# Two-layer trunk: mLSTM mixer, differential attention, MLPs and RMS norms

A Trainium2 kernel in raw Bass, and a series of changes to it. Each change is traced through the code, then its result is given.

The residual stream is held in `h`, spilled to `hspill` and reloaded for each output product, while the kernel runs an mLSTM layer of `MH` = 4 heads, a differential attention layer of `AH` = 8 heads, an MLP after each, and a final norm. Weight panels are loaded into two slots of `w_raw` and split into `w_hi` and `w_lo`; the tensor engine accumulates products into the two halves of `dps`, and the vector engine evacuates them. For each attention head the tensor engine writes the scores of two maps into `aps`, the vector engine takes row maxima, the scalar engine writes exponentials into `ee`, and `combine` merges the maps before the product with `vtok`. `Feed` weaves the projection steps of later heads between these stages. Each engine runs its own program, and counted semaphores order them; dependent vector steps are linked through `dve_chain`.

## The inputs

The reference program's inputs, by name, type and shape:

~~~text
x: float32 [1, 1024, 1024]
ln_mix: float32 [2, 1024]
ln_mlp: float32 [2, 1024]
w_up: float32 [2, 1024, 4096]
w_down: float32 [2, 4096, 1024]
ln_f: float32 [1024]
mlstm_w_in: float32 [1, 1024, 3080]
mlstm_b_gate: float32 [1, 8]
mlstm_norm: float32 [1, 1024]
mlstm_w_out: float32 [1, 1024, 1024]
diff_w_in: float32 [1, 1024, 3072]
diff_lam: float32 [1, 4, 64]
diff_norm: float32 [1, 128]
diff_w_out: float32 [1, 1024, 1024]
ssd_w_in: float32 [0, 1024, 6176]
ssd_conv_w: float32 [0, 4, 4096]
ssd_conv_b: float32 [0, 4096]
ssd_dt_bias: float32 [0, 32]
ssd_A_log: float32 [0, 32]
ssd_D: float32 [0, 32]
ssd_norm: float32 [0, 2048]
ssd_w_out: float32 [0, 2048, 1024]
~~~

## The kernel

This version passes the check below. Parts that the changes do not touch are left out, as marked.

~~~python
import math
import concourse.bass as bass
from concourse import mybir
from contextlib import ExitStack
import numpy as np
D = 1024
S = 1024
P = 128
NT = D // P
HALF = S // 2
NB = S // P
DFF = 4 * D
MH = 4
MV = D // MH
MQ = MV // 2
AH = 8
EPS = 1e-6
CAP = 15.0
NEG = -1e30
BATCHES = [-(-(m + 1) // 3) for m in range(NB)]
BEFORE = [sum(BATCHES[:m]) for m in range(NB)]
BATCH = sum(BATCHES)
RSQRT_LINKS = 9
FEED_AT = [(4, 0, 0), (2, 3, 2), (2, 2, 2), (1, 2, 2), (1, 2, 2), (0, 2, 1), (1, 2, 1), (1, 2, 1),
           (1, 4, 2)]
FEED = 3 * 16
assert sum(map(sum, FEED_AT[:NB])) < 40
SWAP_AT = [1, 3]
MAP = [slice(0, 64), slice(64, 128)]
LAM_INIT = 0.8 - 0.6 * math.exp(-0.3 * 1)
def rope_constants():
    dh = D // (2 * AH)
    inv = (np.float32(10000.0) ** (-np.arange(0, dh, 2, dtype=np.float32) / np.float32(dh))).astype(np.float32)
    ang = np.arange(S, dtype=np.float32)[None, :] * inv[:, None]
    c, s = np.cos(ang), np.sin(ang)
    return (np.concatenate([c, c, c, c], 0).astype(np.float32),
            np.concatenate([-s, s, -s, s], 0).astype(np.float32))
class Chain:
    def __init__(self, engine, sem):
        self.engine, self.sem, self.base, self.n = engine, sem, 0, 0
    def link(self, ins):
        ins.then_inc(self.sem, 1)
        self.n += 1
        self.engine.wait_ge(self.sem, self.base + self.n)
    def turn(self, start, index, per):
        self.base, self.n = start + index * per, 0
    def straight(self, start):
        self.base, self.n = start, 0
class Feed:
    def __init__(self, do, total):
        self.do, self.total, self.at = do, total, 0
    def __call__(self, n):
        end = min(self.at + n, self.total)
        self.do(self.at, end)
        self.at = end
def trunk(nc, x, ln_mix, ln_mlp, w_up, w_down, ln_f, m_w_in, m_b, m_norm, m_w_out,
          a_w_in, a_lam, a_norm, a_w_out, cos_t, sin_t, out):
    f32, f32r, i32 = mybir.dt.float32, mybir.dt.float32r, mybir.dt.int32
    ALU, ACT, AX = mybir.AluOpType, mybir.ActivationFunctionType, mybir.AxisListType
    ds = bass.ds
    G_GATE = 0
    G_MIX = [1, 1 + 24 + 8 + 64]
    G_OUT = [g + 24 for g in G_MIX]
    G_MLP = [g + 8 for g in G_OUT]
    LATE = [MV // P, 1]
    EARLY = [NT - n for n in LATE]
    HID_OUT = [0, 2 * LATE[0] + 64]
    HID_MLP = [n + 2 * late for n, late in zip(HID_OUT, LATE)]
    hspill = nc.dram_tensor("hspill", [P, NT, S], f32, kind="Internal").ap()
    with ExitStack() as ctx:
        def sem(name):
            return ctx.enter_context(nc.semaphore(name))
        def sb(name, shape, dt=f32, stack=ctx):
            return stack.enter_context(nc.sbuf_tensor(name, shape, dt))
        h = sb("h", [P, NT, S])
        rstd_bc = sb("rstd_bc", [P, 2, HALF])
        acc = sb("acc", [P, 2, HALF])
        relu = sb("relu", [P, 2, HALF])
        sq = sb("sq", [P, 2, HALF])
        ident = sb("ident", [P, P])
        ones = sb("ones", [P, P])
        mask_sl = sb("mask_sl", [P, P])
        mask_qk = sb("mask_qk", [P, 3, P], f32r)
        ident_r = sb("ident_r", [P, P], f32r)
        gains = sb("gains", [P, 6 * NT + 1])
        again = sb("again", [P, 1])
        gbias = sb("gbias", [36, 2])
        small = sb("small", [P, 12, NB])
        rstd = sb("rstd", [P, NB])
        cols = sb("cols", [P, 3, NB, MH])
        lam = sb("lam", [P, 4, 64])
        lamc = sb("lamc", [P, 4])
        mst = sb("mst", [MH, NB + 1])
# ... lines 94 to 122 left out
        MIX_IN = [one, two]
        MLP_IN, MLP_HID = [two, one], [one, two]
        NORM_TO = [one, two, two, one]
        def flat(t):
            return t.rearrange("p a b -> p (a b)")
        sc, rowsel, rows = sq, relu, flat(acc[:, :, :])
        mv_cur, mk_cur, mq_cur = m_cur[:, 0:2], m_cur[:, 2], m_cur[:, 3]
        kw, em, pm, qs = (cb[:, 2 * j:2 * j + 2] for j in range(4))
        selrow = flat(cb[:, :, :])
        mask_raw = selrow[:, 0:3 * P].rearrange("p (a b) -> p a b", b=P)
        hnf = flat(hn[:, :, :])
        g_z = flat(rowsel[:, :, :])
        g_ti, g_tf, g_ex = (flat(sc[q:q + MH]) for q in (0, 32, 64))
        g_nlf, g_afloor, g_akey, g_astate = (flat(nm[q:q + MH]) for q in (0, 32, 64, 96))
        g_li, g_nb = hnf[0:MH, 0:S], hnf[0:MH, S:2 * S]
        g_m = m_cur[0:MH, 0]
        g_out = m_cur[:, 1]
        gain = gains[:, 0:5 * NT].rearrange("p (e t) -> p e t", t=NT)
        ROW = [0, 2, 1, 3, 4]
# ... lines 142 to 145 left out
        dps = ctx.enter_context(nc.psum_tensor("dps", [P, 2, HALF], f32))
        aps = ctx.enter_context(nc.psum_tensor("aps", [P, 4, HALF], f32))
        mps = ctx.enter_context(nc.psum_tensor("mps", [P, 2, HALF], f32))
# ... lines 149 to 154 left out
        w_split = sem("w_split")
        const_ok = sem("const_ok")
        half_done = sem("half_done")
        evac = sem("evac")
# ... lines 159 to 190 left out
        def _(sp):
            def load_panel(g, slot, src):
                if g is not None:
                    sp.wait_ge(w_split, g - 2)
                sp.dma_start(w_raw[:, slot], src).then_inc(w_ld[slot], 16)
            def tiles(w, col):
                return w[:, ds(col, P)].rearrange("(t p) n -> p t n", p=P)
            x_v = x[0].rearrange("(n p) d -> p n d", p=P)
            def load_x(start, end):
                for d in range(start, end):
                    sp.dma_start(x_tok[:, :, d * P:(d + 1) * P],
                                 x_v[:, :, d * P:(d + 1) * P]).then_inc(x_ld[d], 16)
# ... lines 203 to 207 left out
            gcol0 = 2 * MH * MQ + 2 * D
            sp.wait_ge(const_ok, 1)
            for j in range(2):
                sp.dma_start(w_raw[:, 0, :, 32 * j:32 * j + MH],
# ... lines 212 to 215 left out
            def mixer_loads(layer):
                def six(i, first=False):
                    g = G_MIX[layer] + 6 * i
                    for p in range(6):
# ... lines 220 to 274 left out
            for n in range(NB):
                sp.wait_ge(f_out, 2 * n + 2)
                sp.dma_start(out_v[:, n], fout[:, n]).then_inc(out_st, 16)
            sp.wait_ge(out_st, 16 * NB)
        @block.gpsimd
        def _(pool):
            nc.gpsimd.memset(w_raw[:, 0], 0.0).then_inc(const_ok, 1)
            nc.gpsimd.memset(ident[:, :], 0.0).then_inc(pool_chain, 1)
            nc.gpsimd.memset(mask_sl[:, :], 0.0).then_inc(pool_chain, 1)
            nc.gpsimd.memset(mask_raw, 0.0).then_inc(pool_chain, 1)
            nc.gpsimd.memset(ones[:, :], 1.0).then_inc(pool_chain, 1)
            pool.wait_ge(pool_chain, 4)
            nc.gpsimd.affine_select(out=ident[:, :], in_=ident[:, :], compare_op=ALU.not_equal,
                                    fill=1.0, base=0, pattern=[[-1, P]],
                                    channel_multiplier=1).then_inc(const_ok, 1)
            nc.gpsimd.affine_select(out=mask_sl[:, :], in_=mask_sl[:, :], compare_op=ALU.is_ge,
                                    fill=NEG, base=0, pattern=[[1, P]],
                                    channel_multiplier=-1).then_inc(const_ok, 1)
            nc.gpsimd.affine_select(out=mask_raw[:, 1], in_=mask_raw[:, 1], compare_op=ALU.is_ge,
                                    fill=NEG, base=0, pattern=[[-1, P]],
                                    channel_multiplier=1).then_inc(const_ok, 1)
            def split(g, slot, use, first=False):
                pool.wait_ge(w_ld[slot], 16 * use)
                if not first:
                    pool.wait_ge(half_done, 2 * (g - 1))
                nc.gpsimd.tensor_tensor(w_hi[:, slot], w_raw[:, slot],
                                        ones[:, :].unsqueeze(1).broadcast_to([P, NT, P]),
                                        ALU.mult).then_inc(pool_chain, 1)
                pool.wait_ge(pool_chain, 4 + g)
                nc.gpsimd.tensor_tensor(w_lo[:, slot], w_raw[:, slot], w_hi[:, slot].bitcast(f32),
                                        ALU.subtract).then_inc(w_split, 1)
            split(1, 1, 1, first=True)
            for n in range(2, 2 * NT):
                pool.wait_ge(emit_hi, n + 1)
                if n >= 4:
                    pool.wait_ge(x_added, n - 3)
                nc.gpsimd.tensor_tensor(acc[:, n % 2], acc[:, n % 2], sq[:, n % 2], ALU.add).then_inc(x_added, 1)
            split(2, 0, 1)
            def pairs(start, end):
                with pool.Fori(0, (end - start) // 2) as i:
                    split(start + 2 * i, 1, i + (start + 1) // 2)
                    split(start + 1 + 2 * i, 0, i + (start + 1) // 2)
# ... lines 317 to 330 left out
            def rotate(hd, j):
                x, partner = a_next[:, j], swap[:, j]
                pool.wait_ge(swapped[j], 64 * hd + 64)
                nc.gpsimd.tensor_tensor(partner, partner, sinb[:, :], ALU.mult).then_inc(pool_rot, 1)
                nc.gpsimd.tensor_tensor(x, x, cosb[:, :], ALU.mult).then_inc(pool_rot, 1)
                pool.wait_ge(pool_rot, 4 * hd + 2 * j + 2)
                nc.gpsimd.tensor_tensor(x, x, partner, ALU.add).then_inc(rot_ready, 1)
            def attention_head(i, a, more=True):
                g = 3 * (a + 1) + G_MIX[1]
                for p in range(3):
                    if p < 2:
                        rotate(2 * i + a, p)
                    if more:
                        split(g + p + 6 * i, (g + p) % 2, (g + p + 1) // 2 + 3 * i)
# ... lines 345 to 362 left out
        def _(pe):
# ... lines 364 to 392 left out
            def sum_squares(e):
                pe.wait_ge(act_ready, 16 * (e + 1))
                if e == 0:
                    pe.wait_ge(x_added, 2 * (NT - 1))
                for j in range(NB):
                    last = nc.tensor.matmul(mps[:, 0, j:j + 1], acc[:, j // 4, (j % 4) * P:(j % 4 + 1) * P],
                                            ones[:, 0:1], start=True, stop=True)
                last.then_inc(ss_done, 1)
            def broadcast_rstd(e):
                pe.wait_ge(rstd_ready, e + 1)
                for j in range(NB):
                    last = nc.tensor.matmul(aps[:, j // 4, (j % 4) * P:(j % 4 + 1) * P],
                                            rstd[:, j:j + 1].broadcast_to([P, P]), ident[:, :],
                                            start=True, stop=True)
                last.then_inc(bc_done, 1)
            def first_panel(g, e):
                half_panel(g, g % 2, 0, *NORM_TO[e], act_ready, 16 * e)
                sum_squares(e)
                half_panel(g, g % 2, 1, *NORM_TO[e], act_ready, 16 * e,
                           hook=lambda: broadcast_rstd(e))
            def panels(g, slot0, n, hi, lo, ready=None, base=0, skip=0):
                for p in range(skip, n):
                    for half in range(2):
                        half_panel(g + p, (slot0 + p) % 2, half, hi, lo,
                                   ready if p == 0 else None, base)
            def mlp(layer):
                g0, e = G_MLP[layer], 2 * layer + 1
                s0 = g0 % 2
                A, H = MLP_IN[layer], MLP_HID[layer]
# ... lines 422 to 425 left out
                def down(c):
                    g = g0 + 16 * c + 8
                    panels(g, s0, 2, *H, ready=hid_ready, base=HID_MLP[layer] + 16 * c)
                    with pe.Fori(1, 4) as i:
                        panels(g + 2 * i, s0, 2, *H)
# ... lines 431 to 435 left out
            def out_tile(layer, half, k):
                g, slot, (hi, lo) = G_OUT[layer], G_OUT[layer] % 2, MIX_IN[layer]
                rh, rl = hi[:, k, half * HALF:(half + 1) * HALF], lo[:, k, half * HALF:(half + 1) * HALF]
                nc.tensor.matmul(dps[:, half], w_hi[:, slot, k], rh, start=(k == 0), stop=False)
                nc.tensor.matmul(dps[:, half], w_lo[:, slot, k], rh, start=False, stop=False)
                return nc.tensor.matmul(dps[:, half], w_hi[:, slot, k], rl, start=False, stop=(k == NT - 1))
            def early_tile(layer, k):
                if 0 <= k < EARLY[layer]:
                    if k == 0:
                        pe.wait_ge(w_split, G_OUT[layer])
                        pe.wait_ge(evac, 2 * G_OUT[layer])
                    pe.wait_ge(y_early, EARLY[0] * layer + k + 1)
                    for half in range(2):
                        out_tile(layer, half, k)
            def out_product(layer):
# ... lines 451 to 457 left out
                with pe.Fori(1, 4) as i:
                    panels(g + 2 * i, g % 2, 2, *MIX_IN[layer])
            pe.wait_ge(const_ok, 4)
            for s in range(NT + 2):
                if s < NT:
# ... lines 463 to 470 left out
                if s == 0:
                    pe.wait_ge(gain_ld, 16 * 5)
                    n_rows = 6 * NT + 1
                    nc.tensor.transpose(mps[:, 1, 0:n_rows], gain_rows,
                                        ident[0:n_rows, 0:n_rows]).then_inc(gain_done, 1)
                if s >= 2:
                    d = s - 2
# ... lines 478 to 491 left out
            def gate_transposes():
                pe.wait_ge(gate_act, 2)
                for c in range(NB):
                    last = nc.tensor.transpose(aps[:, c // 4, (c % 4) * P:(c % 4 + 1) * P],
                                               g_out[:, c * P:(c + 1) * P], ident[:, :])
                last.then_inc(gt_done, 1)
            def mlstm_core(hd, feed, early=lambda s: None):
                feed(8)
                pe.wait_ge(rowsel_ready, 2 * hd + 1)
# ... lines 501 to 537 left out
                for j in range(2):
                    for c in range(NB):
                        last = nc.tensor.transpose(aps[:, 2 * j + c // 4, (c % 4) * P:(c % 4 + 1) * P],
                                                   hn[:, c, j * P:(j + 1) * P], ident[:, :])
                last.then_inc(hy_done, 1)
            panels(G_MIX[0], G_MIX[0] % 2, 6, *one, skip=1)
            gate_transposes()
            with pe.Fori(0, MH - 1) as hd:
                feed = Feed(lambda u, v: dense(one, G_MIX[0] + 6 * (hd + 1), G_MIX[0] % 2, u, v), 6 * 16)
                mlstm_core(hd, feed)
                feed(6 * 16)
            mlstm_core(MH - 1, lambda n: None, lambda s: early_tile(0, s - (NB + 1 - EARLY[0])))
            out_product(0)
            mlp(0)
            def scores(hd, m, first=False):
                n = 8 * hd + m
                w = max(P * (m + 1), 2 * P)
                for c in range(2):
                    if not first:
                        pe.wait_ge(exp_done, 2 * (n - 1) + c + 1)
                    rows_ = slice(m * P, (m + 1) * P)
                    for o in range(0, w, HALF):
                        e = max(min(w, o + HALF), o + 2 * P)
                        to = aps[:, 2 * c + o // HALF, 0:e - o]
                        nc.tensor.matmul(to, q_hi[:, c, rows_], k_st[:, c, o:e], start=True, stop=False)
                        if o // HALF == m // 4:
                            a = max(m % 4 - 1, 0)
                            b = 1 if m % 4 == 0 else 0
                            nc.tensor.matmul(aps[:, 2 * c + o // HALF, a * P:(a + 2) * P], ident_r[:, :],
                                             mask_qk[:, b:b + 2], start=False, stop=False)
                        last = nc.tensor.matmul(to, q_lo[:, c, rows_], k_st[:, c, o:e],
                                                start=False, stop=True)
                    last.then_inc(s_done, 1)
            def attention_start(hd, feed, first=False):
                pe.wait_ge(q_repeated, 64 * hd + 64)
                pe.wait_ge(qk_ready, hd + 1)
                scores(hd, 0, first)
                feed(FEED)
                if not first:
                    attention_end(hd - 1)
                    pe.wait_ge(oy_out, 2 * hd)
                pe.wait_ge(evac, 2 * (G_MIX[1] + 3 * hd + 3))
                for n in range(NB):
                    last = nc.tensor.transpose(mps[:, n // 4, (n % 4) * P:(n % 4 + 1) * P],
                                               a_next[:, 2, n * P:(n + 1) * P], ident[:, :])
                last.then_inc(vt_done, 1)
            def attention_end(hd):
                pe.wait_ge(on_ready, hd + 1)
                for n in range(NB):
                    last = nc.tensor.transpose(mps[:, n // 4, (n % 4) * P:(n % 4 + 1) * P],
                                               o8[:, n], ident[:, :])
                last.then_inc(oy_done, 1)
            def attention_core(hd, feed, early):
                feed(FEED_AT[0][0])
                for s in range(1, NB + 1):
                    if s < NB:
                        scores(hd, s)
                    feed(FEED_AT[s][0])
                    m, n = s - 1, 8 * hd + s - 1
                    pe.wait_ge(comb_ready, n + 1)
                    if m == 0:
                        pe.wait_ge(vt_ready, hd + 1)
                    else:
                        pe.wait_ge(o_out, n)
                    for t in range(BATCHES[m]):
                        u = BEFORE[m] + t
                        if u >= 2:
                            pe.wait_ge(t_out, BATCH * hd + u - 1)
                        for j in range(3 * t, min(3 * t + 3, m + 1)):
                            last = nc.tensor.transpose(mps[:, u % 2, (j % 3) * P:(j % 3 + 1) * P],
                                                       ee[:, 0, j * P:(j + 1) * P], ident[:, :])
                        last.then_inc(t_done, 1)
                    feed(FEED_AT[s][1])
                    pe.wait_ge(t_out, BATCH * hd + BEFORE[m] + BATCHES[m])
                    for j in range(m + 1):
                        last = nc.tensor.matmul(mps[:, 0, 3 * P:4 * P], at[:, j],
                                                vtok[:, j], start=(j == 0), stop=(j == m))
                    last.then_inc(pv_done, 1)
                    feed(FEED_AT[s][2])
                    early(s)
            first_panel(G_MIX[1], 2)
            panels(G_MIX[1], G_MIX[1] % 2, 4, *two, skip=1)
            def one_head(i, a, total=FEED):
                g = G_MIX[1] + 3 * (a + 1) + 1
                feed = Feed(lambda u, v: dense(two, g + 6 * i, g % 2, u, v), total)
                attention_core(2 * i + a, feed, lambda s: None)
                attention_start(2 * i + a + 1, feed)
# ... lines 625 to 643 left out
        def _(act):
# ... lines 645 to 649 left out
            def emit(e, d, half, n, ready, value):
                cut = slice(half * HALF, (half + 1) * HALF)
                act.wait_ge(ready, value)
                if e == 0 and n >= 4:
                    act.wait_ge(x_added, n - 3)
                elif e > 0:
                    act.wait_ge(act_ready, n - 1)
                src = h[:, d, cut]
                nc.scalar.activation((acc if e == 0 and d == 0 else sq)[:, half], src, ACT.Square)
                to = fin if e == 4 else NORM_TO[e][0]
                nc.scalar.activation(to[:, d, cut], src, ACT.Copy,
                                     scale=gain[:, ROW[e], d:d + 1]).then_inc(emit_hi, 1)
# ... lines 662 to 671 left out
            def emissions(e, g):
                for d in range(NT):
                    for half in range(2):
                        emit(e, d, half, 16 * e + 2 * d + half,
                             evac, 2 * (g + d) + half + 1)
# ... lines 677 to 709 left out
            def mlstm_core(hd):
# ... lines 711 to 714 left out
                for s in range(NB + 1):
                    if s < NB:
                        c, n, b = s, 8 * hd + s, s % 2
                        act.wait_ge(a_done, n + 1)
                        if c >= 2:
                            act.wait_ge(n_done, n - 1)
                        nc.scalar.activation(kw[:, b], aps[:, b, 0:P], ACT.Copy, scale=cols[:, 2, c, ds(hd, 1)])
                        nc.scalar.activation(vt[:, b, 0:MV], aps[:, b, P:3 * P], ACT.Copy).then_inc(v_ready, 1)
                        if c >= 2:
                            act.wait_ge(p_ready, n - 1)
                        nc.scalar.activation(em[:, b], nm[:, c // 4, (c % 4) * P:(c % 4 + 1) * P], ACT.Exp,
                                             bias=cols[:, 0, c, ds(hd, 1)]).then_inc(e_ready, 1)
                    if s >= 1:
                        c, n, b = s - 1, 8 * hd + s - 1, (s - 1) % 2
                        act.wait_ge(n_done, n + 1)
                        nc.scalar.activation(hn[:, c], aps[:, 2 + b, 0:MV + 1], ACT.Copy)
                        nc.scalar.activation(mps[:, 1, b * MV:(b + 1) * MV], aps[:, 2 + b, 0:MV], ACT.Square,
                                             accum_out=small[:, 3, c:c + 1]).then_inc(num_out, 1)
            with act.Fori(0, MH) as hd:
                mlstm_core(hd)
            split_y(0)
            emissions(1, G_OUT[0])
            mlp(0)
            act.wait_ge(half_done, 2 * G_MIX[1])
            act.dma_start(cosb[:, :], cos_t).then_inc(cs_ld, 16)
            act.dma_start(sinb[:, :], sin_t).then_inc(cs_ld, 16)
            def swap_halves(hd, j):
                act.wait_ge(evac, 2 * (G_MIX[1] + 3 * hd + j + 1))
                for q, r in enumerate([32, 0, 96, 64]):
                    act.dma_start(swap[32 * q:32 * q + 32, j], a_next[r:r + 32, j]).then_inc(swapped[j], 16)
            def split_q(hd):
                act.wait_ge(rot_ready, 2 * hd + 1)
                for c in range(2):
                    nc.scalar.activation(q_hi[MAP[c], c], a_next[MAP[c], 0], ACT.Copy).then_inc(qk_hi, 1)
            def split_k(hd):
                act.wait_ge(rot_ready, 2 * hd + 2)
                for c in range(2):
                    nc.scalar.activation(k_st[MAP[c], c], a_next[MAP[c], 1], ACT.Copy).then_inc(qk_hi, 1)
            def repeat_q(hd):
                act.wait_ge(qk_hi, 4 * hd + 2)
                for c in range(2):
                    act.dma_start(q_hi[MAP[1 - c], c].bitcast(f32), q_hi[MAP[c], c].bitcast(f32)).then_inc(q_repeated, 16)
                act.wait_ge(q_lo_ready, hd + 1)
                for c in range(2):
                    act.dma_start(q_lo[MAP[1 - c], c].bitcast(f32), q_lo[MAP[c], c].bitcast(f32)).then_inc(q_repeated, 16)
            def exponentials(hd, m):
                n, w = 8 * hd + m, P * (m + 1)
                for c in range(2):
                    act.wait_ge(max_ready, 2 * n + c + 1)
                    if m >= 1 and c == 0:
                        act.wait_ge(t_done, BATCH * hd + BEFORE[m])
                    nc.scalar.activation(ee[:, c, 0:w], flat(aps[:, 2 * c:2 * c + 2])[:, 0:w],
                                         ACT.Exp, bias=small[:, 7 + c, m:m + 1],
                                         accum_out=small[:, 9 + c, m:m + 1]).then_inc(exp_done, 1)
            def attention_start(hd):
                exponentials(hd, 0)
                act.wait_ge(vt_done, hd + 1)
                for j in range(2):
                    last = nc.scalar.activation(vtok[:, 4 * j:4 * j + 4],
                                                mps[:, j].rearrange("p (n d) -> p n d", d=P), ACT.Copy)
                last.then_inc(vt_ready, 1)
            def attention_core(hd, more):
                for s in range(1, NB + 1):
                    m, n = s - 1, 8 * hd + s - 1
                    if s == NB and more:
                        split_q(hd + 1)
                    for t in range(BATCHES[m]):
                        u = BEFORE[m] + t
                        k = min(3, m + 1 - 3 * t)
                        act.wait_ge(t_done, BATCH * hd + u + 1)
                        if m >= 1 and t == 0:
                            act.wait_ge(pv_done, n)
                        nc.scalar.activation(at[:, 3 * t:3 * t + k],
                                             mps[:, u % 2, 0:k * P].rearrange("p (n d) -> p n d", d=P),
                                             ACT.Copy).then_inc(t_out, 1)
                    if s < NB:
                        exponentials(hd, s)
                    elif more:
                        split_k(hd + 1)
                        repeat_q(hd + 1)
                    b = m % 2
                    act.wait_ge(pv_done, n + 1)
                    nc.scalar.activation(o8[:, m], mps[:, 0, 3 * P:4 * P], ACT.Copy,
                                         scale=small[:, 11, m:m + 1])
                    nc.scalar.activation(acc[:, b, 0:P], mps[:, 0, 3 * P:4 * P], ACT.Square,
                                         scale=small[:, 11, m:m + 1],
                                         accum_out=small[:, 3, m:m + 1]).then_inc(o_out, 1)
                    if s in SWAP_AT and more:
                        swap_halves(hd + 1, SWAP_AT.index(s))
                if more:
                    attention_start(hd + 1)
            swap_halves(0, 0)
            swap_halves(0, 1)
            split_q(0)
            split_k(0)
            repeat_q(0)
            attention_start(0)
            with act.Fori(0, AH - 1) as hd:
                attention_core(hd, True)
            attention_core(AH - 1, False)
            split_y(1)
            emissions(3, G_OUT[1])
            mlp(1)
        @block.vector
        def _(dve):
            ch = Chain(dve, dve_chain)
            def emit(e, d, half, n):
                cut = slice(half * HALF, (half + 1) * HALF)
                hi, lo = NORM_TO[e] if e < 4 else (None, None)
                dve.wait_ge(emit_hi, n + 1)
                if e == 0:
                    nc.vector.scalar_tensor_tensor(lo[:, d, cut], h[:, d, cut], gain[:, ROW[e], d:d + 1],
                                                   hi[:, d, cut].bitcast(f32), ALU.mult,
                                                   ALU.subtract).then_inc(act_ready, 1)
                    return
                add = nc.vector.tensor_tensor(acc[:, half], acc[:, half], sq[:, half], ALU.add)
                if e == 4:
                    add.then_inc(act_ready, 1)
                else:
                    nc.vector.scalar_tensor_tensor(lo[:, d, cut], h[:, d, cut], gain[:, ROW[e], d:d + 1],
                                                   hi[:, d, cut].bitcast(f32), ALU.mult,
                                                   ALU.subtract).then_inc(act_ready, 1)
# ... lines 837 to 846 left out
            def norm(e):
                dve.wait_ge(ss_done, e + 1)
                ch.link(nc.vector.tensor_scalar(small[:, 0], mps[:, 0, 0:NB], 1.0 / D, EPS, ALU.mult, ALU.add))
                rsqrt(small[:, 0], rstd[:, :], small[:, 1]).then_inc(rstd_ready, 1)
                if e < 4:
                    dve.wait_ge(bc_done, e + 1)
                    nc.vector.tensor_copy(rstd_bc[:, 0], aps[:, 0])
                    ch.link(nc.vector.tensor_copy(rstd_bc[:, 1], aps[:, 1]))
            def take(g, half, dst, scale=1.0):
                dve.wait_ge(half_done, 2 * g + half + 1)
                nc.vector.scalar_tensor_tensor(dst, dps[:, half], scale, rstd_bc[:, half], ALU.mult,
                                               ALU.mult).then_inc(evac, 1)
            def add_h(g, d, half):
                cut = slice(half * HALF, (half + 1) * HALF)
                dve.wait_ge(half_done, 2 * g + half + 1)
                nc.vector.tensor_tensor(h[:, d, cut], h[:, d, cut], dps[:, half:half + 1] if
                                        isinstance(d, bass.DynSlice) else dps[:, half],
                                        ALU.add).then_inc(evac, 1)
            def split_y(layer):
                hi, lo = MIX_IN[layer]
# ... lines 867 to 874 left out
            def out_product(layer):
                nc.vector.memset(acc[:, :, :], 0.0)
                for d in range(NT):
                    dve.wait_ge(reloaded, 16 * (8 * layer + NT))
                    for half in range(2):
                        add_h(G_OUT[layer] + d, d, half)
                        emit(2 * layer + 1, d, half, 16 * (2 * layer + 1) + 2 * d + half)
            def mlp(layer):
                g0 = G_MLP[layer]
                def up(c, f):
                    for half in range(2):
# ... lines 886 to 888 left out
                        nc.vector.scalar_tensor_tensor(relu[:, half], dps[:, half], 0.0, rstd_bc[:, half],
                                                       ALU.max, ALU.mult).then_inc(evac, 1)
                        dve.wait_ge(sq_ready, 64 * layer + 16 * c + 2 * f + half + 1)
                        hi, lo = MLP_HID[layer]
# ... lines 893 to 904 left out
                    with dve.Fori(0, 4) as i:
                        for p in range(2):
                            up(c + 1, 2 * i + p)
                nc.vector.memset(acc[:, :, :], 0.0)
                e = 2 if layer == 0 else 4
                for d in range(NT):
                    for half in range(2):
                        add_h(g0 + 56 + d, d, half)
                        emit(e, d, half, 16 * (e if layer == 0 else 4) + 2 * d + half)
            dve.wait_ge(const_ok, 4)
            for s in range(NT + 1):
                if s < NT:
                    dve.wait_ge(xt_done, s + 1)
                    for half in range(2):
                        nc.vector.tensor_copy(h[:, s, half * HALF:(half + 1) * HALF],
                                              aps[:, 2 * (s % 2) + half]).then_inc(xt_copied, 1)
                if s == 0:
                    dve.wait_ge(gain_done, 1)
                    nc.vector.tensor_copy(gains[:, :], mps[:, 1, 0:6 * NT + 1]).then_inc(gain_ready, 1)
                    dve.wait_ge(gate_ld, 32)
                    ch.link(nc.vector.tensor_copy(w_hi[:, 0], w_raw[:, 0]))
                    nc.vector.tensor_tensor(w_lo[:, 0], w_raw[:, 0], w_hi[:, 0].bitcast(f32),
                                            ALU.subtract).then_inc(gate_split, 1)
                    dve.wait_ge(gain_ready, 1)
                    nc.vector.tensor_copy(mask_qk[:, :], mask_raw)
                    nc.vector.tensor_copy(ident_r[:, :], ident[:, :])
                if s >= 1:
                    for half in range(2):
                        emit(0, s - 1, half, 2 * (s - 1) + half)
            for half in range(2):
                dve.wait_ge(half_done, half + 1)
                last = nc.vector.tensor_copy(g_z[0:32 + MH, half * HALF:(half + 1) * HALF],
                                             dps[0:32 + MH, half])
                last.then_inc(evac, 1)
            dve.wait_ge(evac, 2)
            norm(0)
            def mlstm_takes(hd, start, end):
                dsts = [(m_next[:, 0], 1.0), (m_next[:, 1], 1.0), (m_next[:, 2], 1.0),
                        (m_next[:, 3], MQ ** -0.5), (mo[:, 0], 1.0), (mo[:, 1], 1.0)]
                for u in range(start, end):
                    if u % 8 == 7:
                        (dst, scale), half = dsts[u // 16], (u // 8) % 2
                        take(G_MIX[0] + 6 * hd + u // 16, half, dst[:, half * HALF:(half + 1) * HALF], scale)
# ... lines 948 to 952 left out
            nc.vector.tensor_scalar(gbias[32:36, 1:2], gbias[32:36, 0:1], 1.0 / CAP, None,
                                    ALU.mult).then_inc(z_ready, 1)
            pairs = selrow[:, 0:P]
            ch.link(nc.vector.tensor_tensor(pairs[:, 0:64], lam[:, 0], lam[:, 1], ALU.mult))
            ch.link(nc.vector.tensor_tensor(pairs[:, 64:128], lam[:, 2], lam[:, 3], ALU.mult))
            nc.vector.tensor_reduce(lamc[:, 2:4], pairs.rearrange("p (a b) -> p a b", a=2),
                                    AX.X, ALU.add).then_inc(lam_sums, 1)
            nc.vector.tensor_scalar(again[:, 0:1], gains[:, 6 * NT:6 * NT + 1], 1.0 - LAM_INIT, None, ALU.mult)
            nc.vector.memset(g_out, 0.0)
# ... lines 962 to 993 left out
            ch.link(last)
            nc.vector.memset(small[:, 0, 0:1], 0.0).then_inc(gates_ready, 1)
            def mlstm_core(hd, feed):
                dve.wait_ge(evac, 2 * (G_MIX[0] + 6 * hd + 4))
                nc.vector.tensor_scalar(flat(rowsel[:, :, :]), rows, ident[:, ds(hd, 1)], None,
# ... lines 999 to 1014 left out
                for s in range(NB + 1):
# ... lines 1016 to 1025 left out
                    if s >= 1:
                        c, n, b = s - 1, 8 * hd + s - 1, (s - 1) % 2
                        dve.wait_ge(n_done, n + 1)
                        nc.vector.scalar_tensor_tensor(st[:, 1 - b], st[:, b],
                                                       sc[:, c // 4, (c % 4 + 1) * P - 1:(c % 4 + 1) * P],
                                                       mps[:, 0, 0:MV + 1], ALU.mult,
                                                       ALU.add).then_inc(st_ready, 1)
                        feed(2 if s < NB else 6)
                dve.wait_ge(num_out, 8 * hd + 8)
# ... lines 1035 to 1057 left out
            PER_HEAD = 9 + RSQRT_LINKS
# ... lines 1059 to 1072 left out
            ch.link(nc.vector.tensor_tensor(lamc[:, 2:3], lamc[:, 1:2], lamc[:, 0:1], ALU.subtract))
            ch.link(nc.vector.tensor_scalar(lamc[:, 0:1], lamc[:, 2:3], -LAM_INIT, None, ALU.add))
            norm(2)
            def attention_takes(p0, j0, start, end):
                for u in range(start, end):
                    if u % 8 == 7:
                        p, half = u // 16, (u // 8) % 2
                        j = (j0 + p) % 3
                        take(G_MIX[1] + p0 + p, half, a_next[:, j, half * HALF:(half + 1) * HALF],
                             64 ** -0.5 if j == 0 else 1.0)
            def split_qk(hd):
                for c in range(2):
                    dve.wait_ge(qk_hi, 4 * hd + c + 1)
                    last = nc.vector.tensor_tensor(q_lo[MAP[c], c], a_next[MAP[c], 0],
                                                   q_hi[MAP[c], c].bitcast(f32), ALU.subtract)
                last.then_inc(q_lo_ready, 1)
                for c in range(2):
                    dve.wait_ge(qk_hi, 4 * hd + c + 3)
                    last = nc.vector.tensor_tensor(k_st[MAP[1 - c], c], a_next[MAP[c], 1],
                                                   k_st[MAP[c], c].bitcast(f32), ALU.subtract)
                last.then_inc(qk_ready, 1)
                dve.wait_ge(q_lo_ready, hd + 1)
            def row_max(hd, m):
                n, w = 8 * hd + m, P * (m + 1)
                for c in range(2):
                    dve.wait_ge(s_done, 2 * n + c + 1)
                    nc.vector.tensor_reduce(small[:, 7 + c, m:m + 1], flat(aps[:, 2 * c:2 * c + 2])[:, 0:w],
                                            AX.X, ALU.max, negate=True).then_inc(max_ready, 1)
            def combine(hd, m):
                n, w = 8 * hd + m, P * (m + 1)
                dve.wait_ge(exp_done, 2 * n + 2)
                ch.link(nc.vector.reciprocal(small[:, 0, m:m + 1], small[:, 10, m:m + 1]))
                ch.link(nc.vector.tensor_scalar(small[:, 1, m:m + 1], small[:, 0, m:m + 1],
                                                small[:, 9, m:m + 1], lamc[:, 0:1], ALU.mult, ALU.mult))
                nc.vector.reciprocal(small[:, 11, m:m + 1], small[:, 9, m:m + 1])
                nc.vector.scalar_tensor_tensor(ee[:, 0, 0:w], ee[:, 1, 0:w], small[:, 1, m:m + 1],
                                               ee[:, 0, 0:w], ALU.mult, ALU.add).then_inc(comb_ready, 1)
            def attention_core(hd, feed, more):
                feed(FEED_AT[0][0])
                for s in range(1, NB):
                    row_max(hd, s)
                    combine(hd, s)
                    feed(sum(FEED_AT[s]))
                if more:
                    split_qk(hd + 1)
                dve.wait_ge(o_out, 8 * hd + 8)
                ch.link(nc.vector.tensor_scalar(small[:, 4], small[:, 3], 1.0 / (D // AH), EPS, ALU.mult,
                                                ALU.add))
                ch.link(rsqrt(small[:, 4], small[:, 2], small[:, 5]))
                nc.vector.tensor_tensor(o8, o8, small[:, 2].unsqueeze(2).broadcast_to([P, NB, P]),
                                        ALU.mult).then_inc(on_ready, 1)
                if more:
                    row_max(hd + 1, 0)
                dve.wait_ge(oy_done, hd + 1)
                dve.wait_ge(spilled, 32)
                for half in range(2):
                    nc.vector.tensor_scalar(flat(h[:, ds(hd, 1), half * HALF:(half + 1) * HALF]),
                                            mps[:, half], again[:, 0:1], None, ALU.mult).then_inc(oy_out, 1)
                if more:
                    combine(hd + 1, 0)
                    feed(FEED)
            attention_takes(0, 0, 0, 3 * 16)
            split_qk(0)
            attention_takes(0, 0, 3 * 16, 4 * 16)
            row_max(0, 0)
            combine(0, 0)
            def one_head(hd, total=FEED):
                attention_core(hd, Feed(lambda u, v: attention_takes(3 * hd + 4, 1, u, v), total), True)
            PER_HEAD = 2 + 2 * NB + RSQRT_LINKS
            start = ch.base + ch.n
            with dve.Fori(0, AH - 2) as hd:
                ch.turn(start, hd, PER_HEAD)
                one_head(hd)
                assert ch.n == PER_HEAD
            ch.straight(start + PER_HEAD * (AH - 2))
            one_head(AH - 2, total=2 * 16)
            attention_core(AH - 1, lambda n: None, False)
            split_y(1)
            out_product(1)
# ... lines 1152 to 1154 left out
            for n in range(NB):
                for j in range(2):
                    dve.wait_ge(ft_done, 2 * n + j + 1)
                    nc.vector.tensor_scalar(fout[:, n, j * HALF:(j + 1) * HALF], aps[:, 2 * (n % 2) + j],
                                            rstd[:, n:n + 1], None, ALU.mult).then_inc(f_out, 1)
_INS = ["x", "ln_mix", "ln_mlp", "w_up", "w_down", "ln_f", "mlstm_w_in", "mlstm_b_gate", "mlstm_norm",
        "mlstm_w_out", "diff_w_in", "diff_lam", "diff_norm", "diff_w_out"]
def kernel(**inputs):
    import concourse.bacc as _bacc
    from concourse.bass_utils import run_bass_kernel_spmd as _run
    nc = _bacc.Bacc("TRN2", target_bir_lowering=False, num_devices=1)
    arrays, args = {}, []
    given = [(n, np.ascontiguousarray(inputs[n])) for n in _INS]
    given += list(zip(("rope_cos", "rope_sin"), rope_constants()))
    for name, a in given:
        arrays[f"in_{name}"] = a
        args.append(nc.dram_tensor(f"in_{name}", a.shape, mybir.dt.from_np(a.dtype), kind="ExternalInput").ap())
    args.append(nc.dram_tensor("out", (1, S, D), mybir.dt.float32, kind="ExternalOutput").ap())
# ... lines 1173 to 1175 left out
~~~

## The check

Each version is built for the chip and then run in the instruction-level simulator with its race detector on. The run must end, and the outputs must be finite and agree with the reference within bounds. A version can fail by a data race (a PSUM bank conflict among them), a semaphore race, a deadlock, NaN or inf, wrong values, a read of memory that it has not written, or a refusal by the build. The simulator fills memory that was never written with NaN and refuses most reads of bytes that still belong to an earlier tile.

## Change 1, to the kernel above

~~~diff
--- before.py
+++ after.py
@@ -80,8 +80,7 @@
         ident = sb("ident", [P, P])
         ones = sb("ones", [P, P])
         mask_sl = sb("mask_sl", [P, P])
-        mask_qk = sb("mask_qk", [P, 3, P], f32r)
-        ident_r = sb("ident_r", [P, P], f32r)
+        mask_qk = sb("mask_qk", [P, P])
         gains = sb("gains", [P, 6 * NT + 1])
         again = sb("again", [P, 1])
         gbias = sb("gbias", [36, 2])
@@ -129,7 +128,6 @@
         mv_cur, mk_cur, mq_cur = m_cur[:, 0:2], m_cur[:, 2], m_cur[:, 3]
         kw, em, pm, qs = (cb[:, 2 * j:2 * j + 2] for j in range(4))
         selrow = flat(cb[:, :, :])
-        mask_raw = selrow[:, 0:3 * P].rearrange("p (a b) -> p a b", b=P)
         hnf = flat(hn[:, :, :])
         g_z = flat(rowsel[:, :, :])
         g_ti, g_tf, g_ex = (flat(sc[q:q + MH]) for q in (0, 32, 64))
@@ -281,7 +279,7 @@
             nc.gpsimd.memset(w_raw[:, 0], 0.0).then_inc(const_ok, 1)
             nc.gpsimd.memset(ident[:, :], 0.0).then_inc(pool_chain, 1)
             nc.gpsimd.memset(mask_sl[:, :], 0.0).then_inc(pool_chain, 1)
-            nc.gpsimd.memset(mask_raw, 0.0).then_inc(pool_chain, 1)
+            nc.gpsimd.memset(mask_qk[:, :], 0.0).then_inc(pool_chain, 1)
             nc.gpsimd.memset(ones[:, :], 1.0).then_inc(pool_chain, 1)
             pool.wait_ge(pool_chain, 4)
             nc.gpsimd.affine_select(out=ident[:, :], in_=ident[:, :], compare_op=ALU.not_equal,
@@ -290,7 +288,7 @@
             nc.gpsimd.affine_select(out=mask_sl[:, :], in_=mask_sl[:, :], compare_op=ALU.is_ge,
                                     fill=NEG, base=0, pattern=[[1, P]],
                                     channel_multiplier=-1).then_inc(const_ok, 1)
-            nc.gpsimd.affine_select(out=mask_raw[:, 1], in_=mask_raw[:, 1], compare_op=ALU.is_ge,
+            nc.gpsimd.affine_select(out=mask_qk[:, :], in_=mask_qk[:, :], compare_op=ALU.is_ge,
                                     fill=NEG, base=0, pattern=[[-1, P]],
                                     channel_multiplier=1).then_inc(const_ok, 1)
             def split(g, slot, use, first=False):
@@ -560,11 +558,6 @@
                         e = max(min(w, o + HALF), o + 2 * P)
                         to = aps[:, 2 * c + o // HALF, 0:e - o]
                         nc.tensor.matmul(to, q_hi[:, c, rows_], k_st[:, c, o:e], start=True, stop=False)
-                        if o // HALF == m // 4:
-                            a = max(m % 4 - 1, 0)
-                            b = 1 if m % 4 == 0 else 0
-                            nc.tensor.matmul(aps[:, 2 * c + o // HALF, a * P:(a + 2) * P], ident_r[:, :],
-                                             mask_qk[:, b:b + 2], start=False, stop=False)
                         last = nc.tensor.matmul(to, q_lo[:, c, rows_], k_st[:, c, o:e],
                                                 start=False, stop=True)
                     last.then_inc(s_done, 1)
@@ -926,8 +919,6 @@
                     nc.vector.tensor_tensor(w_lo[:, 0], w_raw[:, 0], w_hi[:, 0].bitcast(f32),
                                             ALU.subtract).then_inc(gate_split, 1)
                     dve.wait_ge(gain_ready, 1)
-                    nc.vector.tensor_copy(mask_qk[:, :], mask_raw)
-                    nc.vector.tensor_copy(ident_r[:, :], ident[:, :])
                 if s >= 1:
                     for half in range(2):
                         emit(0, s - 1, half, 2 * (s - 1) + half)
@@ -1092,25 +1083,27 @@
                                                    k_st[MAP[c], c].bitcast(f32), ALU.subtract)
                 last.then_inc(qk_ready, 1)
                 dve.wait_ge(q_lo_ready, hd + 1)
-            def row_max(hd, m):
+            def mask_and_max(hd, m):
                 n, w = 8 * hd + m, P * (m + 1)
                 for c in range(2):
                     dve.wait_ge(s_done, 2 * n + c + 1)
+                    diag = aps[:, 2 * c + m // 4, (m % 4) * P:(m % 4 + 1) * P]
+                    ch.link(nc.vector.tensor_tensor(diag, diag, mask_qk[:, :], ALU.add))
                     nc.vector.tensor_reduce(small[:, 7 + c, m:m + 1], flat(aps[:, 2 * c:2 * c + 2])[:, 0:w],
                                             AX.X, ALU.max, negate=True).then_inc(max_ready, 1)
             def combine(hd, m):
                 n, w = 8 * hd + m, P * (m + 1)
                 dve.wait_ge(exp_done, 2 * n + 2)
+                nc.vector.reciprocal(small[:, 11, m:m + 1], small[:, 9, m:m + 1])
                 ch.link(nc.vector.reciprocal(small[:, 0, m:m + 1], small[:, 10, m:m + 1]))
                 ch.link(nc.vector.tensor_scalar(small[:, 1, m:m + 1], small[:, 0, m:m + 1],
                                                 small[:, 9, m:m + 1], lamc[:, 0:1], ALU.mult, ALU.mult))
-                nc.vector.reciprocal(small[:, 11, m:m + 1], small[:, 9, m:m + 1])
                 nc.vector.scalar_tensor_tensor(ee[:, 0, 0:w], ee[:, 1, 0:w], small[:, 1, m:m + 1],
                                                ee[:, 0, 0:w], ALU.mult, ALU.add).then_inc(comb_ready, 1)
             def attention_core(hd, feed, more):
                 feed(FEED_AT[0][0])
                 for s in range(1, NB):
-                    row_max(hd, s)
+                    mask_and_max(hd, s)
                     combine(hd, s)
                     feed(sum(FEED_AT[s]))
                 if more:
@@ -1122,7 +1115,7 @@
                 nc.vector.tensor_tensor(o8, o8, small[:, 2].unsqueeze(2).broadcast_to([P, NB, P]),
                                         ALU.mult).then_inc(on_ready, 1)
                 if more:
-                    row_max(hd + 1, 0)
+                    mask_and_max(hd + 1, 0)
                 dve.wait_ge(oy_done, hd + 1)
                 dve.wait_ge(spilled, 32)
                 for half in range(2):
@@ -1134,11 +1127,11 @@
             attention_takes(0, 0, 0, 3 * 16)
             split_qk(0)
             attention_takes(0, 0, 3 * 16, 4 * 16)
-            row_max(0, 0)
+            mask_and_max(0, 0)
             combine(0, 0)
             def one_head(hd, total=FEED):
                 attention_core(hd, Feed(lambda u, v: attention_takes(3 * hd + 4, 1, u, v), total), True)
-            PER_HEAD = 2 + 2 * NB + RSQRT_LINKS
+            PER_HEAD = 2 + 4 * NB + RSQRT_LINKS
             start = ch.base + ch.n
             with dve.Fori(0, AH - 2) as hd:
                 ch.turn(start, hd, PER_HEAD)
~~~

The causal mask moves from a matmul with `ident_r` to an in-place vector add of a plain `[P, P]` `mask_qk` in `mask_and_max`, `PER_HEAD` grows, and one reciprocal moves up in `combine`. Two things are to be checked: whether `PER_HEAD` equals the links each head makes on `dve_chain`, and whether `diag` covers exactly the diagonal block of finished scores before the maximum and `exponentials` read it.

`PER_HEAD` becomes `2 + 4 * NB + RSQRT_LINKS`, which is 2 + 32 + 9 = 43. In one trip `mask_and_max` runs for `s` 1 to 7 and once for `hd + 1`: eight calls with one link per map, so 16. `combine` also runs eight times with two links, another 16, and the reciprocal that moved up carries no link. The two `ch.link` lines on `small[:, 4]` add 2 and `rsqrt` adds 9. The links come to 43, so `ch.turn(start, hd, PER_HEAD)` gives each trip its true base.

For block `m` the newest 128 keys lie in bank `2 * c + m // 4` from column `(m % 4) * P`, which is `diag`; for `m` = 5 that is columns 128 to 255 of the second bank. `s_done` is raised by the last matmul of map `c`, and the Trainium skill (TensorE: Matmul & The Clock Gate) states that matmuls complete in program order. The add follows `dve.wait_ge(s_done, 2 * n + c + 1)`, its link completes it before `tensor_reduce`, and `exponentials` waits for the resulting `max_ready`. Every reader sees masked scores.

Verdict: it passes the check.

Result: the version passed the check.

## Change 2, on top of change 1

~~~diff
--- before.py
+++ after.py
@@ -22,7 +22,7 @@
 BATCH = sum(BATCHES)
 RSQRT_LINKS = 9
 FEED_AT = [(4, 0, 0), (2, 3, 2), (2, 2, 2), (1, 2, 2), (1, 2, 2), (0, 2, 1), (1, 2, 1), (1, 2, 1),
-           (1, 4, 2)]
+           (1, 4, 4)]
 FEED = 3 * 16
 assert sum(map(sum, FEED_AT[:NB])) < 40
 SWAP_AT = [1, 3]
@@ -904,7 +904,6 @@
                     for half in range(2):
                         add_h(g0 + 56 + d, d, half)
                         emit(e, d, half, 16 * (e if layer == 0 else 4) + 2 * d + half)
-            dve.wait_ge(const_ok, 4)
             for s in range(NT + 1):
                 if s < NT:
                     dve.wait_ge(xt_done, s + 1)
~~~

The last entry of `FEED_AT` becomes `(1, 4, 4)`, and the vector engine's opening wait on `const_ok` is removed. Two things are to be checked: whether the extra `dense` steps after `pv_done` need no `evac` or `w_split` count that itself waits on later tensor-engine work, and whether vector reads of `ident`, `mask_sl` and `mask_qk` are still ordered after the gpsimd writes.

The vector loop over `s` stops at 7, so `FEED_AT[8]` is read by the tensor engine alone. The first eight entries issue 38 steps. Trip `s` = 8 issues 1 and 4 before `pv_done`, which are steps 38 to 42, and then 4 where it issued 2, which are steps 43 to 46. `attention_takes` groups steps in eights, so 40 to 47 form one half, whose panel starts at step 32. Steps 45 and 46 open neither: step 40 is issued ahead of `pv_done` and step 32 at `s` = 6. The same half of `dps` was last filled by steps 24 to 31, and the vector feed passes from 30 to 34 at `s` = 6. Step 47 stays in `attention_start`, so the half still ends there.

`const_ok` reaches 4 through the memset of `w_raw[:, 0]` and the three `affine_select` lines. The tensor engine waits for 4 before the transpose that raises `gain_done`. The vector engine only copies `aps` to `h` before `dve.wait_ge(gain_done, 1)`, so its reads of the three constants follow the gpsimd writes.

Verdict: it passes the check.

Result: the version passed the check.

## Change 3, on top of change 2

~~~diff
--- before.py
+++ after.py
@@ -735,11 +735,10 @@
                 act.wait_ge(evac, 2 * (G_MIX[1] + 3 * hd + j + 1))
                 for q, r in enumerate([32, 0, 96, 64]):
                     act.dma_start(swap[32 * q:32 * q + 32, j], a_next[r:r + 32, j]).then_inc(swapped[j], 16)
-            def split_q(hd):
+            def split_qk(hd):
                 act.wait_ge(rot_ready, 2 * hd + 1)
                 for c in range(2):
                     nc.scalar.activation(q_hi[MAP[c], c], a_next[MAP[c], 0], ACT.Copy).then_inc(qk_hi, 1)
-            def split_k(hd):
                 act.wait_ge(rot_ready, 2 * hd + 2)
                 for c in range(2):
                     nc.scalar.activation(k_st[MAP[c], c], a_next[MAP[c], 1], ACT.Copy).then_inc(qk_hi, 1)
@@ -769,8 +768,6 @@
             def attention_core(hd, more):
                 for s in range(1, NB + 1):
                     m, n = s - 1, 8 * hd + s - 1
-                    if s == NB and more:
-                        split_q(hd + 1)
                     for t in range(BATCHES[m]):
                         u = BEFORE[m] + t
                         k = min(3, m + 1 - 3 * t)
@@ -783,8 +780,7 @@
                     if s < NB:
                         exponentials(hd, s)
                     elif more:
-                        split_k(hd + 1)
-                        repeat_q(hd + 1)
+                        split_qk(hd + 1)
                     b = m % 2
                     act.wait_ge(pv_done, n + 1)
                     nc.scalar.activation(o8[:, m], mps[:, 0, 3 * P:4 * P], ACT.Copy,
@@ -795,11 +791,11 @@
                     if s in SWAP_AT and more:
                         swap_halves(hd + 1, SWAP_AT.index(s))
                 if more:
+                    repeat_q(hd + 1)
                     attention_start(hd + 1)
             swap_halves(0, 0)
             swap_halves(0, 1)
-            split_q(0)
-            split_k(0)
+            split_qk(0)
             repeat_q(0)
             attention_start(0)
             with act.Fori(0, AH - 1) as hd:
~~~

The scalar engine's `split_q` and `split_k` merge into `split_qk`, run after the last `at` copies, and `repeat_q` moves behind the last `o_out` increment. Two things are to be checked: whether the waits on `q_lo_ready`, `o_out` and `q_repeated` form no cycle across engines, and whether `q_hi` and `k_st` are overwritten only after the previous head's `scores` have read them.

In trip `s` = 8 the scalar engine makes the `at` copies, runs `split_qk(hd + 1)`, waits for `pv_done` 8hd+8 and raises `o_out`; `repeat_q(hd + 1)` follows the loop. The vector engine's `split_qk(hd + 1)` waits for `qk_hi` and raises `q_lo_ready` before it reaches `dve.wait_ge(o_out, 8 * hd + 8)`. The tensor engine raises that `pv_done` from `comb_ready` and `t_out`, both earlier than these splits, and before it waits for `q_repeated`. `repeat_q` therefore finds `q_lo_ready` coming from work that needs no `q_repeated`, and its four copies add 64, which `attention_start` expects. No wait points back around.

`scores(hd, 7)` is the last reader of the old `q_hi` and `k_st`. Its last matmuls bring `s_done` to 16hd+15 and 16hd+16, and the Trainium skill (TensorE: Matmul & The Clock Gate) states that matmuls complete in program order. `mask_and_max` waits for each count before raising `max_ready` for that map, and `exponentials(hd, 7)` waits for both raises in trip 7. Both the split in trip 8 and the later copies overwrite operands that have been read.

Verdict: it passes the check.

Result: the version passed the check.

## Change 4, to the kernel above

~~~diff
--- before.py
+++ after.py
@@ -1104,7 +1104,6 @@
                 ch.link(nc.vector.reciprocal(small[:, 0, m:m + 1], small[:, 10, m:m + 1]))
                 ch.link(nc.vector.tensor_scalar(small[:, 1, m:m + 1], small[:, 0, m:m + 1],
                                                 small[:, 9, m:m + 1], lamc[:, 0:1], ALU.mult, ALU.mult))
-                nc.vector.reciprocal(small[:, 11, m:m + 1], small[:, 9, m:m + 1])
                 nc.vector.scalar_tensor_tensor(ee[:, 0, 0:w], ee[:, 1, 0:w], small[:, 1, m:m + 1],
                                                ee[:, 0, 0:w], ALU.mult, ALU.add).then_inc(comb_ready, 1)
             def attention_core(hd, feed, more):
~~~

The reciprocal of `small[:, 9, m:m + 1]` into `small[:, 11, m:m + 1]` is removed from `combine`. Two things are to be checked: whether `small[:, 11, m:m + 1]` holds the intended scale when the scalar engine reads it for `o8` and the `ACT.Square`, and whether `PER_HEAD` still equals the links each head makes on `dve_chain`.

`small` has twelve rows of `NB` columns. In the attention layer `row_max` writes rows 7 and 8, `exponentials` accumulates into rows 9 and 10, and `combine` writes rows 0 and 1. The end of the vector `attention_core` uses rows 4, 2 and 5, and the `ACT.Square` accumulates into row 3. The removed line was the one that put the reciprocal of row 9 into row 11. The scalar engine still passes `scale=small[:, 11, m:m + 1]` to the copy into `o8` and to the `ACT.Square`. Nothing in this sequence now supplies that scale.

`PER_HEAD` is 2 + 16 + 9 = 27 here. The removed reciprocal had no link, and eight calls of `combine` still make 16, so the chain counts hold. `comb_ready` sits on the update of `ee`, which remains, so the transposes, the `at` copies and the product all proceed.

In head 0 the scalar engine therefore passes `act.wait_ge(pv_done, n + 1)` with `m` = 0 and reads `small[:, 11, 0:1]`, which the simulator holds as never written. On a chip the scale would be whatever bytes lay there.

Verdict: it reads memory that it has not written, or goes out of bounds.

Result: the version read memory that it had not written, or went out of bounds.

~~~text
RuntimeError: Attempt to read data for sbuf tensor small (id: 19) accessed memory that's uninitialized
~~~

## Change 5, on top of change 1

~~~diff
--- before.py
+++ after.py
@@ -904,7 +904,6 @@
                     for half in range(2):
                         add_h(g0 + 56 + d, d, half)
                         emit(e, d, half, 16 * (e if layer == 0 else 4) + 2 * d + half)
-            dve.wait_ge(const_ok, 4)
             for s in range(NT + 1):
                 if s < NT:
                     dve.wait_ge(xt_done, s + 1)
@@ -1098,6 +1097,7 @@
                 ch.link(nc.vector.reciprocal(small[:, 0, m:m + 1], small[:, 10, m:m + 1]))
                 ch.link(nc.vector.tensor_scalar(small[:, 1, m:m + 1], small[:, 0, m:m + 1],
                                                 small[:, 9, m:m + 1], lamc[:, 0:1], ALU.mult, ALU.mult))
+                nc.vector.reciprocal(small[:, 11, m:m + 1], small[:, 9, m:m + 1])
                 nc.vector.scalar_tensor_tensor(ee[:, 0, 0:w], ee[:, 1, 0:w], small[:, 1, m:m + 1],
                                                ee[:, 0, 0:w], ALU.mult, ALU.add).then_inc(comb_ready, 1)
             def attention_core(hd, feed, more):
~~~

The vector engine's opening wait on `const_ok` is removed, and `combine` writes the reciprocal into `small[:, 11, m:m + 1]` a second time, before the update of `ee`. Two things are to be checked: whether vector reads of `ident`, `mask_sl` and `mask_qk` are still ordered after the gpsimd writes, and whether both writes of `small[:, 11, m:m + 1]` finish before the scalar engine reads it.

Four gpsimd instructions raise `const_ok`: the memset of `w_raw[:, 0]` and the `affine_select` lines on `ident`, `mask_sl` and `mask_qk`. The tensor engine waits for all four before its first transposes, one of which raises `gain_done` in trip `s == 0`. Ahead of `dve.wait_ge(gain_done, 1)` the vector engine only copies `aps` into `h`. Its reads of the three constants stand after that wait, so they follow the gpsimd writes.

Both reciprocals in `combine` read `small[:, 9, m:m + 1]`, complete since `dve.wait_ge(exp_done, 2 * n + 2)`, so they write the same value. Two linked instructions stand between them. After the second comes the update of `ee`, which raises `comb_ready`; the Trainium skill (PSUM — Partial Sum Buffer) states that the vector queue is strict FIFO, and the kernel above, which passes, has its reciprocal into row 11 at this same place. The tensor engine waits for `comb_ready` before the work that raises `pv_done`, and the scalar engine reads row 11 after `pv_done`. The next head's writes follow `dve.wait_ge(o_out, 8 * hd + 8)`, raised after those reads. The added line has no link, so `PER_HEAD` stays 43.

Verdict: it passes the check.

Result: the version passed the check.
